# A change to a kernel

A Trainium2 kernel in raw Bass. Each change is traced through the code before it is run; then its result is given, and at the end why.

## The inputs

From the reference program:

~~~python
D_MODEL = 1024
BATCH = 1
SEQ = 512
DEPTH = 2
DEC_BATCH = 1
DEC_SEQ = 32
PAST_LEN = 256
CHUNK = 64
HEAD_DIM = 64
N_HEADS_A = 8
N_HEADS_B = 8
WIDTH_A = N_HEADS_A * HEAD_DIM
WIDTH_B = N_HEADS_B * HEAD_DIM
MIX_WIDTH = WIDTH_A + WIDTH_B
IDX_HEADS = 8
IDX_DIM = 64
TOPK_MAX = 256
Q_BLOCK = 128
N_BUCKETS = 32
T5_MAX_DISTANCE = 128
D_FF = 2816
CONV_WIDTH = 3
EPS = 1e-6
PROJ_SPLITS = (WIDTH_A, WIDTH_A, WIDTH_A, WIDTH_B, WIDTH_B, WIDTH_B, IDX_HEADS * IDX_DIM, IDX_DIM, IDX_HEADS)
PROJ_WIDTH = 3 * WIDTH_A + 3 * WIDTH_B + IDX_HEADS * IDX_DIM + IDX_DIM + IDX_HEADS
kernel_name = "hybrid_stickbreaking_dsa_convffn_step"
_drawn_inputs = setup_inputs
def setup_inputs(seed: int = 0) -> dict:
    key = jax.random.key(seed)
    ks = jax.random.split(key, 20)
    f32 = jnp.float32
    nrm = lambda k, shape, s=1.0: jax.random.normal(k, shape, f32) * s
    return {
        "x_prompt": nrm(ks[0], (BATCH, SEQ, D_MODEL)),
        "x_sample": nrm(ks[1], (DEC_BATCH, DEC_SEQ, D_MODEL)),
        "cache_a_k": nrm(ks[2], (DEPTH, DEC_BATCH, PAST_LEN, N_HEADS_A, HEAD_DIM)),
        "cache_a_v": nrm(ks[3], (DEPTH, DEC_BATCH, PAST_LEN, N_HEADS_A, HEAD_DIM)),
        "cache_b_k": nrm(ks[4], (DEPTH, DEC_BATCH, PAST_LEN, N_HEADS_B, HEAD_DIM)),
        "cache_b_v": nrm(ks[5], (DEPTH, DEC_BATCH, PAST_LEN, N_HEADS_B, HEAD_DIM)),
        "cache_idx_k": nrm(ks[6], (DEPTH, DEC_BATCH, PAST_LEN, IDX_DIM)),
        "state_ffn_conv": nrm(ks[7], (DEPTH, DEC_BATCH, CONV_WIDTH - 1, 2 * D_FF)),
        "rel_bias": nrm(ks[8], (N_BUCKETS, N_HEADS_B), 0.5),
        "norm1": 1.0 + nrm(ks[9], (DEPTH, D_MODEL), 0.01),
        "w_in": nrm(ks[10], (DEPTH, D_MODEL, PROJ_WIDTH), D_MODEL ** -0.5),
        "q_norm": 1.0 + nrm(ks[11], (DEPTH, HEAD_DIM), 0.01),
        "k_norm": 1.0 + nrm(ks[12], (DEPTH, HEAD_DIM), 0.01),
        "w_out": nrm(ks[13], (DEPTH, MIX_WIDTH, D_MODEL), MIX_WIDTH ** -0.5),
        "norm2": 1.0 + nrm(ks[14], (DEPTH, D_MODEL), 0.01),
        "w_up": nrm(ks[15], (DEPTH, D_MODEL, 2 * D_FF), D_MODEL ** -0.5),
        "conv_w": nrm(ks[16], (DEPTH, CONV_WIDTH, 2 * D_FF), CONV_WIDTH ** -0.5),
        "conv_b": nrm(ks[17], (DEPTH, 2 * D_FF), 0.01),
        "w_down": nrm(ks[18], (DEPTH, D_FF, D_MODEL), D_FF ** -0.5),
    }
def setup_inputs(seed=0):
    import zlib
    import numpy as np
    out = dict(_drawn_inputs(seed))
    spreads = {}
    factors = {'q_norm': 8.0, 'k_norm': 6.074, 'norm2': 3.924, 'conv_b': 4.445}
    for name, (base, spread) in spreads.items():
        noise = np.random.default_rng([zlib.crc32(name.encode()), seed]).standard_normal(out[name].shape)
        drawn = base * np.exp(spread * noise) if base else spread * noise
        out[name] = __import__('jax').numpy.asarray(drawn.astype(out[name].dtype))
    for name, factor in factors.items():
        out[name] = (out[name] * factor).astype(out[name].dtype)
    return out
~~~

## The kernel

This version passes the check below. Parts that the changes do not touch are left out, as marked.

~~~python
from contextlib import ExitStack
import math
import numpy as np
import concourse.bass as bass
from concourse import mybir
F32 = mybir.dt.float32
F32R = mybir.dt.float32r
BF16 = mybir.dt.bfloat16
ALU = mybir.AluOpType
ACT = mybir.ActivationFunctionType
P = 128
DM, SEQ, DEPTH, DEC, PAST = 1024, 512, 2, 32, 256
CHUNK, HD, NH, IDX_HEADS = 64, 64, 8, 8
DFF = 2816
EPS = 1e-6
N_BUCKETS, T5_MAX = 32, 128
TOK = SEQ + DEC
HALF = TOK // 2
KT = DM // P
PAIRS = NH // 2
QB = SEQ // P
KS = PAST + DEC
# ... lines 23 to 26 left out
PARTS = [8, 8, FT - 16]
UFT = 2 * FT
# ... lines 29 to 35 left out
LINE = 640
# ... lines 37 to 39 left out
WOFF = [sum((b + 1) * P for b in range(c)) for c in range(QB + 1)]
def t5_bucket_of(rel):
    half, exact = N_BUCKETS // 2, N_BUCKETS // 4
# ... lines 43 to 49 left out
def constants():
    k, q = np.arange(P)[:, None], np.arange(P)[None, :]
    ident = (k == q)
# ... lines 53 to 60 left out
class Events:
    def __init__(self, sem, keys, by=1):
        by_layer = keys if isinstance(keys, dict) else {l: keys for l in range(DEPTH)}
        self.sem = sem
# ... lines 65 to 69 left out
        self.total = len(self.nth) * by
    def at(self, layer, key):
        return self.nth[(layer, key)]
    def last(self, layer, key):
# ... lines 74 to 80 stand in the diff
    turn, leave = [("T", "av", PAIRS - 1), ("T", "ak", 0)], []
    def take():
        half = halves.pop(0)
        if half[3] == 1:
            leave.append(("E", *half[1:3]))
        return [half]
# ... lines 87 to 101 left out
    bq, bk, bv = product("bq", 0), product("bk", 0), product("bv", 3)
# ... lines 103 to 107 left out
def b_phase():
    extra = {i: [] for i in range(len(B_TILES) + 2)}
    late = {i: [] for i in range(len(B_TILES) + 2)}
    for p in range(1, PAIRS):
        i = 2 * QB * (p - 1) - 1
        halves = product("bq", p)
        if p > 1:
# ... lines 115 to 124 stand in the diff
        extra[i + 6] += [("Y", "bk", p)]
        extra[i + 6] += [("M", "bk", p)]
        extra[i + 7] += [("W", "bk", p)]
        extra[i + 8] += [("T", "bk", p)]
    extra[1] += [("T", "bk", 0)]
    n = len(B_TILES)
    for i in range(9):
        late[2 * i + 1] += [("TOPK", 1)]
    for j in range(KT // 2):
        extra[25 + j] += [("O", j)]
# ... lines 135 to 151 stand in the diff
    halves = product("ik", 0)
    q_halves = product("iq", 0)
    norm = [("R", 1), ("Y", "R", 1), ("M", "R", 1), ("E", "ik", 0)]
    s = [("LK", "i"), halves[0], halves[1], ("LG",)]
    s += [q_halves[0]] + norm + [q_halves[1]] if l == 0 else norm + q_halves
    s += [("E", "iq", 0)]
    s += product("iq", 1) + [("E", "iq", 1), ("kci",), ("LK", "a"), ("T", "ik", 0), ("IDX", 0)]
# ... lines 159 to 173 left out
    for part, n in enumerate(PARTS):
# ... lines 175 to 183 left out
        last = part == len(PARTS) - 1
# ... lines 185 to 212 left out
        for st in body:
# ... lines 214 to 227 left out
def trunk(nc, io, out):
# ... lines 229 to 246 left out
    with ctx:
        def sb(name, shape, dt=F32):
            return ctx.enter_context(nc.sbuf_tensor(name, shape, dt))
# ... lines 250 to 263 left out
        act_hi = sb("act_hi", [P, PARTS[0], TOK], F32R)
        act_lo = sb("act_lo", [P, PARTS[0], TOK], F32R)
        strip = sb("strip", [P, NH, SEQ])
        bias_s = sb("bias_s", [P, 2, KS])
# ... lines 268 to 274 stand in the diff
        q_smp = sb("q_smp", [P, PAIRS, 2, DEC])
        ks_t = {"a": sb("ksa_t", [P, PAIRS, KS]), "b": sb("ksb_t", [P, PAIRS, KS])}
        vs_nat = {"a": sb("vsa", [P, SKB, NH * HD]), "b": sb("vsb", [P, SKB, NH * HD])}
        cache = sb("cache", [P, 2, NH * HD])
        excl = sb("excl", [P, WOFF[QB]], BF16)
        excl_s = sb("excl_s", [DEC, KS], BF16)
# ... lines 281 to 283 left out
        ident, ones, head_ones, anti = (cf[:, i, :] for i in range(4))
        neg_tri_r, neg_ones_r = cr[:, 0, :], cr[:, 1, :]
        neg_tri, neg_ones = neg_tri_r.bitcast(F32), neg_ones_r.bitcast(F32)
        ident_b, causal_b, rep_b = (cb[:, i, :] for i in range(3))
        with ExitStack() as same:
# ... lines 289 to 295 stand in the diff
        sq = sb("sq", [P, 2, TOK])
        nraw = sb("nraw", [P, TOK])
        rows = sb("rows", [P, QB, P])
# ... lines 299 to 301 left out
        qk_gain = sb("qk_gain", [P, 2])
        par = sb("par", [P, 6, UFT])
        top8 = sb("top8", [P, QB - 1, 8])
        stat = sb("stat", [P, 4, 4])
# ... lines 306 to 317 left out
        g_ps = [ctx.enter_context(nc.psum_tensor(f"g_ps{i}", [P, 2, 512], F32)) for i in range(2)]
        a_pair = [ctx.enter_context(nc.psum_tensor(f"a_ps{i}", [P, 2, 512], F32)) for i in range(2)]
        a_ps = [a_pair[i // 2][:, i % 2, :] for i in range(4)]
# ... lines 321 to 324 left out
        def ev(name, keys, by=1):
            return Events(sem(name), keys, by)
# ... lines 327 to 354 left out
        kc_done = ev("kc_done", ["i", "a", "b"])
# ... lines 356 to 361 left out
        i_full = ev("i_full", itiles)
        i_relu = ev("i_relu", itiles)
        i_add = ev("i_add", itiles)
        tk_done = ev("tk_done", ["p", "s"])
# ... lines 366 to 376 left out
        o_full = ev("o_full", [("a", p) for p in range(PAIRS)] + [("a", "s")] + [("b", p) for p in range(PAIRS)] + [("b", "s")])
        o_out = ev("o_out", [("a", p) for p in range(PAIRS)] + [("a", "s")] + [("b", p) for p in range(PAIRS)] + [("b", "s")])
        btiles = B_TILES
# ... lines 380 to 386 stand in the diff
        o_hi = ev("o_hi", list(range(KT)))
        o_split = ev("o_split", list(range(KT)))
        c_tap = ev("c_tap", [(n, f) for f in range(FT) for n in ("ua", "ug")])
        c_done = ev("c_done", [(n, f) for f in range(FT) for n in ("ua", "ug")])
        silu = ev("silu", list(range(FT)))
        a_prod = ev("a_prod", list(range(FT)))
        a_hi = ev("a_hi", list(range(FT)))
# ... lines 394 to 412 left out
        def halves(ap):
            return ap.rearrange("p (a b) -> p a b", a=2)
# ... lines 415 to 421 left out
        def unit_source(l, n):
            kind, i = units[n]
            if kind in ("wo",):
                src = io["w_out"][l][:, i * P:(i + 1) * P]
            elif kind == "ua":
                src = io["w_up"][l][:, i * P:(i + 1) * P]
            elif kind == "ug":
                src = io["w_up"][l][:, DFF + i * P:DFF + (i + 1) * P]
            elif kind == "wd":
                part, m = divmod(i, KT)
                r0 = sum(PARTS[:part]) * P
                src = io["w_down"][l][r0:r0 + PARTS[part] * P, m * P:(m + 1) * P]
            else:
# ... lines 435 to 437 left out
                src = io["w_in"][l][:, at + i * P:at + i * P + w]
            return src.rearrange("(k p) c -> p k c", p=P)
        q_use = [("iq", p) for p in range(PAIRS)] + [("aq", p) for p in range(PAIRS)] + [("bq", p) for p in range(PAIRS)]
        k_use = [("ik", 0)] + [("ak", p) for p in range(PAIRS)] + [("bk", p) for p in range(PAIRS)]
        def q_slot(kind, p):
            return q_use.index((kind, p)) % 2
        def k_slot(kind, p):
# ... lines 445 to 451 stand in the diff
        def z_view(c):
            bank, off = [(0, 0), (1, 0), (2, 0), (1, COLS[1])][c]
            return a_ps[bank][:, off:off + COLS[c]]
        def w_view(t, c):
            off = [0, 512, 1024, 512 + COLS[1]][c]
            return t[:, off:off + COLS[c]]
        ZB = [(0, 512), (512, 512), (1024, 256)]
# ... lines 459 to 471 stand in the diff
            bank, off = [(0, 0), (1, 0), (2, 0), (1, COLS[1])][c]
            return a_wts(e, bank)[:, off:off + COLS[c]]
        def prob_f(j):
            return prob[:].rearrange("p a b -> p (a b)")[:, 0:TOK] if j % 2 == 0 else nraw[:]
# ... lines 476 to 480 left out
        def x_high(act, which, j):
            act.activation(prob_f(j), x_t[:, j, :], ACT.Copy, scale=gains[:, which - 1, j:j + 1])
            act.drain()
            act.activation(h_hi[:, j, :], prob_f(j), ACT.Copy).then_inc(xg_done.sem, 1)
# ... lines 485 to 509 left out
        def b_width(t):
            return KS if t[0] == "s" else (t[1] + 1) * P
# ... lines 512 to 635 left out
                        sp.wait_ge(r_done.sem, r_done.last(l, ("bk", PAIRS - 1)))
                    sp.dma_start(gains[:], io["gains"][l]).then_inc(gains_in.sem, 16)
                    sp.dma_start(qk_gain[:], io["qk_gain"][l]).then_inc(gains_in.sem, 16)
# ... lines 639 to 687 left out
        def _(act):
# ... lines 689 to 694 left out
            for l, st in steps:
# ... lines 696 to 725 left out
                        act.wait_ge(g_full.sem, g_full.at(l, ("N", *sq_keys[i - 2][1:])))
# ... lines 727 to 736 left out
                elif k == "T":
# ... lines 738 to 758 left out
                    else:
# ... lines 760 to 765 left out
                        else:
                            act.activation(rows[:], g[:, 0, :].rearrange("p (t c) -> p t c", t=QB), ACT.Copy)
                            ins = act.activation(rows_s[:], g[0:DEC, 1, 0:P], ACT.Copy)
# ... lines 769 to 771 left out
                elif k == "IDX":
                    for b in range(1, IB):
                        for e in range(2):
                            key = (st[1], b, e)
                            i = itiles.index(key)
                            n, w, nq = idx_shape(b)
# ... lines 778 to 789 left out
                elif k == "AP":
                    h = st[1]
                    for j in (1, 2, 0):
                        o, w = ZB[j][0], SPLIT_W[j]
                        act.wait_ge(a_sp.sem, a_sp.at(l, (h, j)))
                        if h == 0 and j == 1:
                            if l:
                                act.wait_ge(g_full.sem, g_full.last(l, ("G", "wd", 3 * KT - 1)))
                        act.activation(sp_hi[:, o:o + w], work[:, o:o + w], ACT.Copy).then_inc(s_hi.sem, 1)
                elif k == "AX":
# ... lines 800 to 803 left out
                    elif h == 0 and l:
                        act.wait_ge(o_full.sem, o_full.last(l, ("b", "s")))
                        act.wait_ge(a_prod.sem, a_prod.last(l, FT - 1))
                    for j, (o, w) in enumerate(ZB):
                        ins = act.activation(a_wts(h, j), a_ps[j][:, 0:w], ACT.Exp)
                    ins.then_inc(a_w.sem, 1)
                elif k == "ASZ":
                    for j, (r, o, w) in enumerate(((P, 0, 512), (DEC, 512, 256))):
# ... lines 812 to 814 left out
                        act.activation(work[0:r, o:o + w], work[0:r, o:o + w], ACT.Ln, bias=one_c[0:r, 0:1]).then_inc(a_ln.sem, 1)
                elif k == "ASS":
                    act.wait_ge(as_full.sem, as_full.at(l, "s"))
                    act.wait_ge(o_full.sem, o_full.at(l, ("a", PAIRS - 1)))
                    act.activation(wts[:, 0:512], a_ps[0][:, 0:512], ACT.Exp)
                    act.activation(wts[0:DEC, 512:768], a_ps[1][0:DEC, 0:256], ACT.Exp).then_inc(a_w.sem, 1)
                elif k == "BX":
# ... lines 822 to 845 stand in the diff
                    act.wait_ge(o_out.sem, o_out.at(l, ("a" if j < PAIRS else "b", "s")))
                    if j == 0:
                        act.wait_ge(tk_done.sem, tk_done.at(l, "s"))
                    if j == PAIRS:
                        act.wait_ge(v_out.sem, v_out.at(l, "b"))
                    act.activation(o_high(j), o_t[:, j, :], ACT.Copy).then_inc(o_hi.sem, 1)
# ... lines 852 to 864 left out
                elif k == "F":
# ... lines 866 to 880 left out
                    for lo, src in ((0, cbuf["ua"][:, 0:SEQ]), (SEQ, cbuf["ua"][:, SEQ + 2:U - 2])):
                        ins = act.activation(act_hi[:, j, lo:lo + (SEQ if lo == 0 else DEC)], src, ACT.Copy)
                    ins.then_inc(a_hi.sem, 1)
                elif k == "tail":
# ... lines 885 to 887 left out
                    ins = act.activation(tail_nat[:], g[0:UFT, 0, :].rearrange("p (a c) -> p a c", a=4), ACT.Copy)
# ... lines 889 to 907 left out
        def _(pe):
# ... lines 909 to 921 left out
            for l, st in steps:
# ... lines 923 to 972 left out
                elif k == "kc":
                    pe.wait_ge(cache_in[st[1]].sem, cache_in[st[1]].at(l, "k"))
                    for p in range(PAIRS):
                        for t in range(2):
                            mm = pe.transpose(g[:, p // 2, (p % 2) * 256 + t * P:(p % 2) * 256 + (t + 1) * P], cache[:, t, p * P:(p + 1) * P], ident)
                    mm.then_inc(g_full.sem, 1)
                elif k == "kci":
                    pe.wait_ge(cache_in["i"].sem, cache_in["i"].at(l, "k"))
                    for t in range(2):
                        mm = pe.transpose(g[:, 0, t * P:(t + 1) * P], cache[:, t, 0:P], ident)
                    mm.then_inc(g_full.sem, 1)
                elif k == "R":
# ... lines 985 to 991 left out
                    for a in range(2):
                        mm = pe.matmul(a_ps[a][:, 0:HALF], ones, sq[:, 1, a * HALF:(a + 1) * HALF], start=True, stop=True)
                    mm.then_inc(r_full.sem, 1)
                elif k == "N":
                    st = ("S", *st[1:])
                    pe.wait_ge(sq_done.sem, sq_done.at(l, st))
                    for a in range(2):
                        mm = pe.matmul(g[:, a, 0:HALF], head_ones, sq_slot(st)[:, a * HALF:(a + 1) * HALF], start=True, stop=True)
                    mm.then_inc(g_full.sem, 1)
                elif k == "T":
                    kind, p = st[1], st[2]
                    if kind == "bk":
                        pe.wait_ge(r_done.sem, r_done.at(l, ("bk", p)))
# ... lines 1005 to 1007 left out
                    src = rows_source(kind, p)[0:c]
                    for t in range(QB):
                        pe.transpose(g[:, 0, t * P:t * P + c], src[:, t * P:(t + 1) * P], ident[0:c, 0:c])
                    pe.transpose(g[0:DEC, 1, 0:c], src[:, SEQ:TOK], ident[0:c, 0:c]).then_inc(g_full.sem, 1)
                elif k == "tail":
                    pe.wait_ge(a_hi.sem, a_hi.at(l, FT - 1))
                    for j in range(4):
                        mm = pe.transpose(g[0:UFT, 0, j * P:(j + 1) * P], tails[:, j, :], ident)
                    mm.then_inc(g_full.sem, 1)
                elif k == "IDX":
                    p = st[1]
                    pe.wait_ge(e_done.sem, e_done.at(l, ("E", "iq", p)))
                    if p == 0:
                        pe.wait_ge(ikdup.sem, ikdup.at(l, "i"))
                        pe.wait_ge(kc_done.sem, kc_done.at(l, "i"))
                        if l:
                            pe.wait_ge(o_out.sem, o_out.last(l, ("b", "s")))
                        pe.wait_ge(v_done.sem, v_done.at(l, ("R", 1)))
                        if l:
                            pe.wait_ge(g_free[3].sem, g_free[3].last(l, slot_last[(3, l - 1)]))
                    for b in range(1, IB):
                        q0, w, nq = idx_shape(b)
                        for e in range(2):
                            i = itiles.index((p, b, e))
                            r = slice(e * HD, (e + 1) * HD)
# ... lines 1033 to 1039 stand in the diff
                    pe.wait_ge(e_done.sem, e_done.at(l, ("E", "ak", p)))
                    if h == 0:
                        pe.wait_ge(i_relu.sem, i_relu.at(l, itiles[-1]))
# ... lines 1043 to 1052 stand in the diff
                    h = st[1]
                    pe.wait_ge(a_sp.sem, a_sp.at(l, (h, 1)))
                    last = w_view(work, QB - 1)
                    pe.matmul(z_view(3), neg_tri, last, start=False, stop=False, skip_group_check=True)
                    for c in (2, 1, 0):
                        pe.wait_ge(s_hi.sem, s_hi.at(l, (h, c)))
                        z = z_view(c)
# ... lines 1060 to 1063 left out
                    for c in (2, 1, 0):
# ... lines 1065 to 1069 left out
                        for d in range(c, QB - 1):
                            mask = neg_tri_r if d == c else neg_ones_r
                            mm = pe.matmul(z[:, (d - c) * P:], mask, w_view(sp_lo, d), start=False, stop=(c == 0 and d == QB - 2), skip_group_check=True)
                    mm.then_inc(as_full.sem, 1)
                elif k == "flip":
                    i = st[1]
                    b, w = bias_tiles[i]
                    if i == 0:
                        pe.wait_ge(pro_line, 16 * (2 * NH + 1))
# ... lines 1079 to 1092 left out
                elif k in ("ASZ", "ASS", "ASV"):
                    zs = [a_ps[0][:, 0:256], a_ps[0][:, 256:512], a_ps[1][0:DEC, 0:256]]
                    if k == "ASZ":
                        pe.wait_ge(a_w.sem, a_w.at(l, NH - 1))
                        pe.wait_ge(kc_done.sem, kc_done.at(l, "a"))
# ... lines 1098 to 1103 left out
                        for h in range(NH):
                            mm = pe.matmul(zs[2][:, h * DEC:(h + 1) * DEC], ident_b[0:DEC, 0:DEC], causal_b[0:DEC, 0:DEC], start=False, stop=False, skip_group_check=True)
                        mm.then_inc(az_full.sem, 1)
                    elif k == "ASS":
# ... lines 1108 to 1114 left out
                        pe.matmul(zs[2], neg_tri[0:DEC, 0:DEC], sps[2], start=False, stop=True, skip_group_check=True).then_inc(as_full.sem, 1)
                    else:
                        pe.wait_ge(a_w.sem, a_w.at(l, "s"))
                        pe.wait_ge(o_out.sem, o_out.at(l, ("a", PAIRS - 1)))
                        for p in range(PAIRS):
                            for kb in range(SKB):
                                r, o = (P, kb * 256) if kb < 2 else (DEC, 512)
# ... lines 1122 to 1162 stand in the diff
                        pe.wait_ge(bt_out.sem, bt_out.at(l, (2 * st[1] + 1, QB - 1)))
                        v_product(pe, l, "b", st[1])
                    else:
                        pe.wait_ge(bt_out.sem, bt_out.at(l, ("s", 1)))
                        pe.wait_ge(vcache_in["b"].sem, vcache_in["b"].at(l, "v"))
                        pe.wait_ge(o_out.sem, o_out.at(l, ("b", PAIRS - 1)))
                        for p in range(PAIRS):
                            for kb in range(SKB):
                                r = P if kb < 2 else DEC
                                o = (p // 2) * 384 + kb * P + (p % 2) * 64
                                mm = pe.matmul(a_ps[3][:, p * 64:(p + 1) * 64], vs_nat["b"][0:r, kb, p * P:(p + 1) * P], wts[0:r, o:o + 64],
                                               start=(kb == 0), stop=(kb == SKB - 1))
                        mm.then_inc(o_full.sem, 1)
        @block.vector
        def _(dve):
# ... lines 1178 to 1184 stand in the diff
            dve.drain()
            dve.memset(excl[0:CHUNK, CHUNK:P], -BIG)
            dve.drain()
            dve.sem_inc(pro_set, 1)
            topk = [topk_rounds(dve, l) for l in range(DEPTH)]
            for l, st in steps:
# ... lines 1191 to 1198 left out
                elif k == "kc":
                    dve.wait_ge(g_full.sem, g_full.at(l, st))
                    if l:
                        dve.wait_ge(o_full.sem, o_full.last(l, (st[1], "s")))
# ... lines 1203 to 1206 left out
                    dve.sem_inc(kc_done.sem, 1)
                    freed(dve, l, st)
                elif k == "kci":
                    dve.wait_ge(g_full.sem, g_full.at(l, st))
                    if l:
                        dve.wait_ge(i_full.sem, i_full.last(l, itiles[-1]))
                    dve.tensor_copy(iks_t[:, 0:PAST], gslot(l, st)[:, 0, 0:PAST])
                    dve.drain()
                    dve.sem_inc(kc_done.sem, 1)
# ... lines 1216 to 1228 left out
                elif k == "X":
                    if st == ("X", 2, 0):
                        dve.wait_ge(g_full.sem, g_full.at(l, ("N", "bk", PAIRS - 1)))
# ... lines 1232 to 1241 left out
                    if st == ("X", 1, 0):
                        dve.wait_ge(r_full.sem, r_full.last(l, ("R", 2)))
                    squares(dve, st[2])
                elif k == "M":
# ... lines 1246 to 1250 left out
                    if st[1] == "R":
                        dve.scalar_tensor_tensor(rstd[:], va[:], 1.5, vb[:], ALU.add, ALU.mult)
                    else:
                        dve.scalar_tensor_tensor(vb[:], va[:], 1.5, vb[:], ALU.add, ALU.mult)
                    dve.drain()
                    if st[1] == "R":
                        dve.sem_inc(r_done.sem, 1)
                elif k == "W":
# ... lines 1259 to 1274 stand in the diff
                        dve.drain()
                        dve.tensor_copy(ks_t["b"][:, p, PAST:KS], k_t[:, k_slot("bk", p), SEQ:TOK])
                    dve.drain()
                    dve.sem_inc(r_done.sem, 1)
                elif k == "E":
                    kind, p = st[1], st[2]
                    dve.wait_ge(g_full.sem, g_full.at(l, ("G", kind, p)))
# ... lines 1282 to 1290 stand in the diff
                                if l:
# ... lines 1292 to 1298 stand in the diff
                        elif p >= 2:
                            dve.wait_ge(g_full.sem, g_full.at(l, ("T", kind, p - 2)))
                        elif kind == "av":
                            dve.wait_ge(x_split.sem, x_split.at(l, ("X", 1, KT - 1)))
                        else:
                            dve.wait_ge(g_full.sem, g_full.at(l, ("T", "av", PAIRS - 2 + p)))
                        c = HD + IDX_HEADS if kind == "ik" else P
                        dst = rows_source(kind, p)[0:c]
                        dve.tensor_tensor(halves(dst), gview(l, ("G", kind, p), c), halves(rstd[0:c, :]), ALU.mult)
                        dve.drain()
                        if kind == "ik":
                            if l:
                                dve.wait_ge(i_full.sem, i_full.last(l, itiles[-1]))
# ... lines 1312 to 1319 left out
                            dve.wait_ge(sq_done.sem, sq_done.at(l, sq_keys[sq_keys.index(("S", kind, p)) - 1]))
# ... lines 1321 to 1324 left out
                    else:
                        col = p if kind == "ua" else FT + p
                        u = ubuf[kind]
                        if p == 0:
                            dve.wait_ge(r_done.sem, r_done.at(l, ("R", 2)))
                            dve.wait_ge(bt_out.sem, bt_out.at(l, ("s", 1)))
# ... lines 1331 to 1360 left out
                elif k == "IDX":
                    for b in range(1, IB):
                        for e in range(2):
                            key = (st[1], b, e)
                            i = itiles.index(key)
                            q0, w, nq = idx_shape(b)
# ... lines 1367 to 1372 left out
                            dst = score_of(b)
# ... lines 1374 to 1383 left out
                elif k == "AZ":
# ... lines 1385 to 1388 left out
                    else:
                        if l:
                            dve.wait_ge(c_done.sem, c_done.last(l, ("ug", FT - 1)))
                    for j in (1, 2, 0):
                        o, w = ZB[j]
                        dve.tensor_scalar(work[:, o:o + w], a_ps[j][:, 0:w], ZCAP, None, ALU.min).then_inc(a_min.sem, 1)
                elif k == "AP":
                    h = st[1]
                    for j in (1, 2, 0):
                        o, w = ZB[j]
                        dve.wait_ge(a_ln.sem, a_ln.at(l, (h, j)))
                        dve.tensor_tensor(work[:, o:o + w], work[:, o:o + w], a_ps[j][:, 0:w], ALU.max).then_inc(a_sp.sem, 1)
                    dve.wait_ge(s_hi.sem, s_hi.at(l, (h, 0)))
                    dve.tensor_tensor(sp_lo[:, 0:SPLIT_W[0]], work[:, 0:SPLIT_W[0]], sp_hi[:, 0:SPLIT_W[0]].bitcast(F32), ALU.subtract).then_inc(s_lo0.sem, 1)
                elif k == "ASZ":
                    dve.wait_ge(az_full.sem, az_full.at(l, "s"))
                    dve.wait_ge(as_full.sem, as_full.at(l, NH - 1))
                    views = ((P, 0, 512, a_ps[0]), (DEC, 512, 256, a_ps[1]))
                    for j, (r, o, w, z) in enumerate(views):
                        dve.tensor_scalar(work[0:r, o:o + w], z[0:r, 0:w], ZCAP, None, ALU.min).then_inc(a_min.sem, 1)
                elif k == "ASP":
                    views = ((P, 0, 512, a_ps[0]), (DEC, 512, 256, a_ps[1]))
                    for j, (r, o, w, z) in enumerate(views):
                        dve.wait_ge(a_ln.sem, a_ln.at(l, ("s", j)))
                        dve.tensor_tensor(work[0:r, o:o + w], work[0:r, o:o + w], z[0:r, 0:w], ALU.max).then_inc(a_sp.sem, 1)
                elif k == "ASV":
                    o_evac(dve, l, "a", "s")
# ... lines 1416 to 1439 stand in the diff
                    j = st[1]
                    dve.wait_ge(o_hi.sem, o_hi.at(l, j))
                    dve.tensor_tensor(act_hi[:, j, :], o_t[:, j, :], o_high(j).bitcast(F32), ALU.subtract).then_inc(o_split.sem, 1)
        @block.gpsimd
        def _(pool):
            for l, st in steps:
# ... lines 1446 to 1455 left out
                elif k == "AP":
                    h = st[1]
                    for j in (1, 2):
# ... lines 1459 to 1469 stand in the diff
        ("p_ik", (DEPTH, 1, SEQ, HD)), ("p_conv", (DEPTH, 1, 2, 2 * DFF)),
        ("s_ak", (DEPTH, 1, DEC, NH, HD)), ("s_av", (DEPTH, 1, DEC, NH, HD)),
        ("s_bk", (DEPTH, 1, DEC, NH, HD)), ("s_bv", (DEPTH, 1, DEC, NH, HD)),
        ("s_ik", (DEPTH, 1, DEC, HD)), ("s_conv", (DEPTH, 1, 2, 2 * DFF))]
def kernel(**inputs):
# ... lines 1475 to 1486 left out
    for name, a in data.items():
        arrays["in_" + name] = a
        io[name] = nc.dram_tensor("in_" + name, a.shape, mybir.dt.from_np(a.dtype), kind="ExternalInput").ap()
# ... lines 1490 to 1502 left out
~~~

## The check

Each version is built for the chip and then run in the instruction-level simulator with its race detector on. The run must end, and the outputs must be finite and agree with the reference within bounds. A version can fail by a data race, a semaphore race, a deadlock, NaN or inf, wrong values, a read of memory that it has not written, or a refusal by the build. The simulator fills memory that was never written with NaN and refuses most reads of bytes that still belong to an earlier tile.

## Change 1, to the kernel above

~~~diff
--- before.py
+++ after.py
@@ -74,7 +74,7 @@
         return self.nth[(layer - 1, key)]
 def product(kind, i):
     return [("G", kind, i, 0), ("G", kind, i, 1)]
-B_TILES = [(h, b) for h in range(NH) for b in range(QB)] + [("s", 0), ("s", 1)]
+B_TILES = [(2 * p + e, b) for p in range(PAIRS) for b in range(QB) for e in range(2)] + [("s", 0), ("s", 1)]
 def a_phase():
     fill = [("aq", 1), ("ak", 1), ("aq", 2), ("ak", 2), ("aq", 3), ("ak", 3), ("bv", 0), ("bv", 1), ("bv", 2)]
     halves = [half for u in fill for half in product(*u)]
@@ -115,10 +115,8 @@
             late[i - 1] += [halves[0]]
         extra[i + 1] += [halves[1], ("E", "bq", p)]
         late[i + 1] += [("S", "bq", p)]
-        late[i + 2] += [("N", "bq", p)]
         halves = product("bk", p)
-        extra[i + 3] += [halves[0], ("Y", "bq", p)]
-        extra[i + 3] += [("M", "bq", p)]
+        extra[i + 3] += [halves[0], ("N", "bq", p), ("Y", "bq", p), ("M", "bq", p)]
         extra[i + 4] += [("W", "bq", p), halves[1], ("E", "bk", p)]
         late[i + 4] += [("S", "bk", p)]
         late[i + 5] += [("N", "bk", p)]
@@ -135,17 +133,15 @@
     extra[n - 1] += [("G", "wo", 0, 0)]
     extra[n] += [("G", "wo", 1, 0)]
     s = []
-    for i in range(n + 2):
-        if i <= n:
-            s += [("BL", i)]
-        s += extra[i]
-        if i >= 3 and B_TILES[i - 3][1] == QB - 1 and B_TILES[i - 3][0] % 2:
-            s += [("BV", B_TILES[i - 3][0] // 2)]
-        if i >= 2:
-            s += [("BT", i - 2)]
-        if i < n:
-            s += [("BX", i)]
-        s += late[i]
+    for j in range(n // 2 + 1):
+        if j < n // 2:
+            s += [("BL", j), ("BX", 2 * j), ("BX", 2 * j + 1), ("BR", j)]
+        s += extra[2 * j]
+        if j >= 2 and B_TILES[2 * j - 4][1] == QB - 1:
+            s += [("BV", (j - 2) // QB)]
+        if j:
+            s += [("BT", 2 * j - 2), ("BT", 2 * j - 1)]
+        s += late[2 * j] + extra[2 * j + 1] + late[2 * j + 1]
     s += [("BV", "s")]
     return s
 def layer_steps(l):
@@ -268,7 +264,7 @@
         raw = sb("raw", [P, RAW, KT, P])
         w_hi = sb("w_hi", [P, SPLIT, KT, P], F32R)
         w_lo = sb("w_lo", [P, SPLIT, KT, P], F32R)
-        q_pad = sb("q_pad", [P, 2, 2, TOK])
+        q_t = sb("q_t", [P, 2, TOK])
         k_t = sb("k_t", [P, 2, TOK])
         ik_t = sb("ik_t", [P, TOK])
         iks_t = sb("iks_t", [P, KS])
@@ -289,7 +285,7 @@
             work = same.enter_context(nc.sbuf_tensor("work", [P, WOFF[QB]], F32))
         sp_lo = sb("sp_lo", [P, WOFF[QB]], F32R)
         wts = sb("wts", [P, WOFF[QB]])
-        prob = sb("prob", [P, 2, SEQ])
+        prob = sb("prob", [P, 4, SEQ])
         rstd = sb("rstd", [P, TOK])
         va = sb("va", [P, TOK])
         vb = sb("vb", [P, TOK])
@@ -380,7 +376,7 @@
         bl_full = ev("bl_full", btiles)
         b_max = ev("b_max", btiles)
         b_exp = ev("b_exp", btiles)
-        b_rcp = ev("b_rcp", btiles)
+        b_rcp = ev("b_rcp", list(range(len(btiles) // 2)))
         b_nrm = ev("b_nrm", btiles)
         bt_full = ev("bt_full", btiles)
         bt_out = ev("bt_out", btiles)
@@ -445,7 +441,7 @@
             return k_use.index((kind, p)) % 2
         def rows_source(kind, p):
             if (kind, p) == ("bv", PAIRS - 1):
-                return spare[:, 256:256 + TOK]
+                return spare[:, 0:TOK]
             if kind in ("av", "bv"):
                 return (nraw, vb)[p % 2][:]
             return k_t[:, k_slot(kind, p), :]
@@ -459,13 +455,18 @@
         SPLIT_W = [512, COLS[1], 256]
         sp_hi = act_hi[:, PAIRS:KT, :].rearrange("p a b -> p (a b)")
         def relu_of(i):
-            return prob[:, i % 4, :] if i % 4 < 2 else work[:, (i % 4 - 2) * SEQ:(i % 4 - 1) * SEQ]
+            return prob[:, i % 4, :]
         spare = o_t[:, PAIRS:KT, :].rearrange("p a b -> p (a b)")[:, WOFF[QB]:]
         def a_wts(h, j):
             o, w = ZB[j]
             if h % 2 == 0:
                 return wts[:, o:o + w]
-            return prob[:, j, :] if j < 2 else spare[:, 0:w]
+            return prob[:, j, 0:w]
+        def bt_bank(i):
+            t = btiles[i]
+            if t[0] != "s" and t[1] < 2:
+                return a_ps[2][:, (i % 2) * 256:(i % 2) * 256 + 256]
+            return a_ps[2 + i % 2]
         def pair_weights(w, e, c):
             if w == "b":
                 return w_view((wts, work)[e], c)
@@ -822,24 +823,25 @@
                     i = st[1]
                     w = b_width(btiles[i])
                     act.wait_ge(b_max.sem, b_max.at(l, btiles[i]))
-                    if i >= 2:
-                        act.wait_ge(bt_full.sem, bt_full.at(l, btiles[i - 2]))
-                    act.activation(prob[:, i % 2, 0:w], a_ps[i % 2][:, 0:w], ACT.Exp,
+                    if i >= 4:
+                        act.wait_ge(bt_full.sem, bt_full.at(l, btiles[i - 4]))
+                    act.activation(prob[:, i % 4, 0:w], a_ps[i % 2][:, 0:w], ACT.Exp,
                                    bias=stat[:, i % 4, 1:2], accum_out=stat[:, i % 4, 2:3]).then_inc(b_exp.sem, 1)
                 elif k == "BT":
                     t = btiles[st[1]]
+                    src = bt_bank(st[1])
                     act.wait_ge(bt_full.sem, bt_full.at(l, t))
                     if t[0] == "s":
-                        act.activation(wts[:, t[1] * 384:t[1] * 384 + 256], a_ps[2][:, 0:256], ACT.Copy)
-                        act.activation(wts[0:DEC, t[1] * 384 + 256:t[1] * 384 + 384], a_ps[2][0:DEC, 256:384], ACT.Copy).then_inc(bt_out.sem, 1)
+                        act.activation(wts[:, t[1] * 384:t[1] * 384 + 256], src[:, 0:256], ACT.Copy)
+                        act.activation(wts[0:DEC, t[1] * 384 + 256:t[1] * 384 + 384], src[0:DEC, 256:384], ACT.Copy).then_inc(bt_out.sem, 1)
                     else:
                         b = t[1]
                         n = min(b + 1, QB - 1)
                         dest = (wts, work)[t[0] % 2]
                         dst = dest[:].rearrange("p (c q) -> p c q", q=P)[:, b:b + 3 * (n - 1) + 1:3, :]
-                        ins = act.activation(dst, a_ps[2][:, 0:n * P].rearrange("p (c q) -> p c q", q=P), ACT.Copy)
+                        ins = act.activation(dst, src[:, 0:n * P].rearrange("p (c q) -> p c q", q=P), ACT.Copy)
                         if b == QB - 1:
-                            ins = act.activation(w_view(dest, b), a_ps[2][:, b * P:(b + 1) * P], ACT.Copy)
+                            ins = act.activation(w_view(dest, b), src[:, b * P:(b + 1) * P], ACT.Copy)
                         ins.then_inc(bt_out.sem, 1)
                 elif k == "O":
                     j = st[1]
@@ -1033,7 +1035,7 @@
                             if i >= 4:
                                 pe.wait_ge(i_relu.sem, i_relu.at(l, itiles[i - 4 + (1 - e)]))
                             keys = ik_t[r, 0:w] if b < QB else iks_t[r, 0:w]
-                            pe.matmul(a_ps[i % 4][0:nq, 0:w], q_pad[r, q_slot("iq", p), e, q0:q0 + nq], keys, start=True, stop=True).then_inc(i_full.sem, 1)
+                            pe.matmul(a_ps[i % 4][0:nq, 0:w], q_t[r, q_slot("iq", p), q0:q0 + nq], keys, start=True, stop=True).then_inc(i_full.sem, 1)
                 elif k == "AZ":
                     h = st[1]
                     p, e = divmod(h, 2)
@@ -1043,10 +1045,13 @@
                         pe.wait_ge(pro_turned, len(bias_tiles))
                     else:
                         pe.wait_ge(a_w.sem, a_w.at(l, h - 1))
-                    ks = k_t[:, k_slot("ak", p), :]
+                    r = slice(e * HD, (e + 1) * HD)
+                    ks, q = k_t[r, k_slot("ak", p), :], q_t[r, q_slot("aq", p), :]
                     for c in range(QB):
                         z = z_view(c)
-                        pe.matmul(z, ks[:, c * P:(c + 1) * P], q_pad[:, q_slot("aq", p), e, c * P:SEQ], start=(c < 3), stop=False, skip_group_check=True)
+                        pe.matmul(z, ks[:, c * P:(c + 1) * P], q[:, c * P:SEQ], start=(c < 3), stop=False, skip_group_check=True)
+                    for c in range(QB):
+                        z = z_view(c)
                         mm = pe.matmul(z[:, 0:P], ident_b, causal_b, start=False, stop=False, skip_group_check=True)
                     mm.then_inc(az_full.sem, 1)
                 elif k == "AS":
@@ -1122,41 +1127,50 @@
                                 mm = pe.matmul(a_ps[3][:, p * 64:(p + 1) * 64], vs_nat["a"][0:r, kb, p * P:(p + 1) * P], wts[0:r, o + p * 64:o + (p + 1) * 64],
                                                start=(kb == 0), stop=(kb == SKB - 1))
                         mm.then_inc(o_full.sem, 1)
-                elif k == "BL" and st[1] < len(btiles):
-                    i = st[1]
-                    t = btiles[i]
-                    h, b = t
-                    w = b_width(t)
-                    z = a_ps[i % 2][:, 0:w]
-                    if i == 0:
+                elif k == "BL":
+                    j = st[1]
+                    pair = btiles[2 * j:2 * j + 2]
+                    b = pair[0][1]
+                    w = b_width(pair[0])
+                    if j == 0:
                         pe.wait_ge(a_w.sem, a_w.at(l, "s"))
-                    if i >= 2:
-                        pe.wait_ge(b_exp.sem, b_exp.at(l, btiles[i - 2]))
-                    if t == (0, 1):
+                    else:
+                        pe.wait_ge(b_exp.sem, b_exp.at(l, btiles[2 * j - 1]))
+                    if (0, 1) in pair:
                         pe.wait_ge(tk_done.sem, tk_done.at(l, "p"))
-                    if h == "s":
+                    if pair[0][0] == "s":
+                        pe.wait_ge(kc_done.sem, kc_done.at(l, "b"))
+                        pe.wait_ge(tk_done.sem, tk_done.at(l, "s"))
+                        for half in range(2):
+                            z = a_ps[half][:, 0:w]
+                            for r in range(2):
+                                p = 2 * half + r
+                                pe.matmul(z[r * 64:(r + 1) * 64, :], q_smp[:, p, :, :], ks_t["b"][:, p, :], start=True, stop=False, skip_group_check=True)
+                            pe.matmul(z, rep_b[0:DEC, :], excl_s[:], start=False, stop=True, skip_group_check=True).then_inc(bl_full.sem, 1)
+                    else:
+                        p = pair[0][0] // 2
                         if b == 0:
-                            pe.wait_ge(kc_done.sem, kc_done.at(l, "b"))
-                            pe.wait_ge(tk_done.sem, tk_done.at(l, "s"))
-                        for r in range(2):
-                            p = 2 * b + r
-                            pe.matmul(z[r * 64:(r + 1) * 64, :], q_smp[:, p, :, :], ks_t["b"][:, p, :], start=True, stop=False, skip_group_check=True)
-                        pe.matmul(z, rep_b[0:DEC, :], excl_s[:], start=False, stop=True, skip_group_check=True).then_inc(bl_full.sem, 1)
-                    else:
-                        p, e = divmod(h, 2)
-                        if b == 0 and e == 0:
                             pe.wait_ge(r_done.sem, r_done.at(l, ("bk", p)))
-                        pe.matmul(z, q_pad[:, q_slot("bq", p), e, b * P:(b + 1) * P], k_t[:, k_slot("bk", p), 0:w], start=True, stop=False)
-                        pe.matmul(z, ident_b, excl[:, WOFF[b]:WOFF[b] + w], start=False, stop=True).then_inc(bl_full.sem, 1)
+                        for e in range(2):
+                            r = slice(e * HD, (e + 1) * HD)
+                            pe.matmul(a_ps[e][:, 0:w], q_t[r, q_slot("bq", p), b * P:(b + 1) * P], k_t[r, k_slot("bk", p), 0:w], start=True, stop=False)
+                        for e in range(2):
+                            pe.matmul(a_ps[e][:, 0:w], ident_b, excl[:, WOFF[b]:WOFF[b] + w], start=False, stop=True).then_inc(bl_full.sem, 1)
                 elif k == "BT":
                     i = st[1]
+                    if i % 2 == 0 and i:
+                        pe.wait_ge(bt_out.sem, bt_out.at(l, btiles[i - 1]))
+                    if i % 2 and btiles[i][1] == 2:
+                        p = btiles[i][0] // 2
+                        pe.wait_ge(o_out.sem, o_out.at(l, ("b", p - 1) if p else ("a", "s")))
+                    if btiles[i] == ("s", 1):
+                        pe.wait_ge(o_out.sem, o_out.at(l, ("b", PAIRS - 1)))
                     pe.wait_ge(b_nrm.sem, b_nrm.at(l, btiles[i]))
-                    if i:
-                        pe.wait_ge(bt_out.sem, bt_out.at(l, btiles[i - 1]))
                     w = b_width(btiles[i])
+                    to = bt_bank(i)
                     for c in range((w + P - 1) // P):
                         n = min(P, w - c * P)
-                        mm = pe.transpose(a_ps[2][0:n, c * P:(c + 1) * P], prob[:, i % 2, c * P:c * P + n], ident)
+                        mm = pe.transpose(to[0:n, c * P:(c + 1) * P], prob[:, i % 4, c * P:c * P + n], ident)
                     mm.then_inc(bt_full.sem, 1)
                 elif k == "BV":
                     if st[1] != "s":
@@ -1178,7 +1192,6 @@
             dve.wait_ge(pro_in, 112)
             dve.tensor_copy(cb[:], cb_f32)
             dve.tensor_copy(cr[:], cr_f32)
-            dve.memset(q_pad[:], 0.0)
             dve.memset(q_smp[:], 0.0)
             dve.memset(one_c[:], 1.0)
             dve.memset(excl[:, 0:P], 0.0)
@@ -1259,16 +1272,14 @@
                     kind, p = st[1], st[2]
                     if kind == "bq":
                         q_free(dve, l, "bq", p)
-                        for e in range(2):
-                            r = slice(e * HD, (e + 1) * HD)
-                            dve.scalar_tensor_tensor(q_pad[r, q_slot("bq", p), e, :], nraw[r, :], qk_gain[r, 0:1], vb[r, :], ALU.mult, ALU.mult)
+                        dve.scalar_tensor_tensor(q_t[:, q_slot("bq", p), :], nraw[:], qk_gain[:, 0:1], vb[:], ALU.mult, ALU.mult)
                         dve.drain()
                         if p == 1:
                             dve.wait_ge(o_full.sem, o_full.at(l, ("a", "s")))
                         for pair in (range(2) if p == 1 else [p] if p else []):
                             for e in range(2):
                                 r = slice(e * HD, (e + 1) * HD)
-                                dve.tensor_copy(q_smp[r, pair, e, :], q_pad[r, q_slot("bq", pair), e, SEQ:TOK])
+                                dve.tensor_copy(q_smp[r, pair, e, :], q_t[r, q_slot("bq", pair), SEQ:TOK])
                     else:
                         k_free(dve, l, "bk", p)
                         dve.scalar_tensor_tensor(k_t[:, k_slot("bk", p), :], nraw[:], qk_gain[:, 1:2], vb[:], ALU.mult, ALU.mult)
@@ -1282,9 +1293,7 @@
                     g = gview(l, ("G", kind, p))
                     if kind in ("iq", "aq"):
                         q_free(dve, l, kind, p)
-                        for e in range(2):
-                            r = slice(e * HD, (e + 1) * HD)
-                            dve.scalar_tensor_tensor(halves(q_pad[r, q_slot(kind, p), e, :]), g[r], HD ** -0.5, halves(rstd[r, :]), ALU.mult, ALU.mult)
+                        dve.scalar_tensor_tensor(halves(q_t[:, q_slot(kind, p), :]), g, HD ** -0.5, halves(rstd[:]), ALU.mult, ALU.mult)
                         if kind == "aq":
                             dve.drain()
                             if p == 0:
@@ -1292,7 +1301,7 @@
                                     dve.wait_ge(o_full.sem, o_full.last(l, ("b", "s")))
                             for e in range(2):
                                 r = slice(e * HD, (e + 1) * HD)
-                                dve.tensor_copy(q_smp[r, p, e, :], q_pad[r, q_slot(kind, p), e, SEQ:TOK])
+                                dve.tensor_copy(q_smp[r, p, e, :], q_t[r, q_slot(kind, p), SEQ:TOK])
                     elif kind in ("ik", "av", "bv", "ak"):
                         if kind in ("ik", "ak"):
                             k_free(dve, l, kind, p)
@@ -1416,24 +1425,23 @@
                 elif k == "AW":
                     o_evac(dve, l, "a", st[1])
                 elif k == "BL":
-                    i = st[1]
-                    if i < len(btiles):
+                    for i in (2 * st[1], 2 * st[1] + 1):
                         t = btiles[i]
                         w = b_width(t)
                         dve.wait_ge(bl_full.sem, bl_full.at(l, t))
                         if i >= 4:
                             dve.wait_ge(b_nrm.sem, b_nrm.at(l, btiles[i - 4]))
-                        else:
-                            if l:
-                                dve.wait_ge(b_nrm.sem, b_nrm.last(l, btiles[i - 4]))
+                        elif l:
+                            dve.wait_ge(b_nrm.sem, b_nrm.last(l, btiles[i - 4]))
                         bias = bias_s[:, t[1], :] if t[0] == "s" else strip[:, t[0], SEQ - w:SEQ]
                         dve.tensor_tensor_reduce(a_ps[i % 2][:, 0:w], a_ps[i % 2][:, 0:w], bias, 1.0, TAKEN, ALU.add, ALU.max, stat[:, i % 4, 0:1])
                         dve.drain()
                         dve.tensor_scalar(stat[:, i % 4, 1:2], stat[:, i % 4, 0:1], -1.0, None, ALU.mult).then_inc(b_max.sem, 1)
-                    if i:
-                        dve.wait_ge(b_exp.sem, b_exp.at(l, btiles[i - 1]))
-                        s = (i - 1) % 4
-                        dve.reciprocal(stat[:, s, 3:4], stat[:, s, 2:3]).then_inc(b_rcp.sem, 1)
+                elif k == "BR":
+                    j = st[1]
+                    dve.wait_ge(b_exp.sem, b_exp.at(l, btiles[2 * j + 1]))
+                    c = 2 * (j % 2)
+                    dve.reciprocal(stat[:, c:c + 2, 3:4], stat[:, c:c + 2, 2:3]).then_inc(b_rcp.sem, 1)
                 elif k == "BV":
                     o_evac(dve, l, "b", st[1])
                 elif k == "O":
@@ -1459,11 +1467,11 @@
                         o, w = ZB[j][0], SPLIT_W[j]
                         pool.wait_ge(s_hi.sem, s_hi.at(l, (h, j)))
                         pool.tensor_tensor(sp_lo[:, o:o + w], work[:, o:o + w], sp_hi[:, o:o + w].bitcast(F32), ALU.subtract).then_inc(s_lo.sem, 1)
-                elif k == "BL" and st[1]:
-                    i = st[1] - 1
-                    w = b_width(btiles[i])
-                    pool.wait_ge(b_rcp.sem, b_rcp.at(l, btiles[i]))
-                    pool.tensor_scalar(prob[:, i % 2, 0:w], prob[:, i % 2, 0:w], stat[:, i % 4, 3:4], 1.0, ALU.mult, ALU.mult).then_inc(b_nrm.sem, 1)
+                elif k == "BR":
+                    pool.wait_ge(b_rcp.sem, b_rcp.at(l, st[1]))
+                    for i in (2 * st[1], 2 * st[1] + 1):
+                        w = b_width(btiles[i])
+                        pool.tensor_scalar(prob[:, i % 4, 0:w], prob[:, i % 4, 0:w], stat[:, i % 4, 3:4], 1.0, ALU.mult, ALU.mult).then_inc(b_nrm.sem, 1)
 _OUT = [("y_p", (1, SEQ, DM)), ("y_s", (1, DEC, DM)),
         ("p_ak", (DEPTH, 1, SEQ, NH, HD)), ("p_av", (DEPTH, 1, SEQ, NH, HD)),
         ("p_bk", (DEPTH, 1, SEQ, NH, HD)), ("p_bv", (DEPTH, 1, SEQ, NH, HD)),
~~~

### Trace

1. Hunks in diff order.
   - `B_TILES`: tiles now run pair, block, head, so tile i has e = i % 2. There are 32 prompt tiles plus two sample tiles, n = 34.
   - `b_phase`: ("N","bq",p) moves to `extra[i + 3]`. The loop goes by tile pairs j = 0..17 with a new step `BR`.
   - `q_pad` [P,2,2,TOK] becomes `q_t` [P,2,TOK], and `prob` grows from two slots to four.
   - `b_rcp` is counted per pair. `rows_source` for bv 3 becomes `spare[:, 0:TOK]`. `relu_of` and odd-head `a_wts` move into `prob`. `bt_bank` is new, over PSUM banks a_ps[2] and a_ps[3].
   - ACT: `BX` uses `prob[:, i % 4]`, `BT` reads `bt_bank`.
   - PE: IDX, AZ and BL use 64-row slices of q_t. The `BT` waits are redrawn.
   - DVE: the q_pad memset is gone, `W` and `E` write whole q_t, BL handles two tiles, BR does one reciprocal over two stat slots. Pool: BR normalises two tiles.

2. Step list. extra and late hold indices 0..35, and the loop reaches extra[35] at j = 17. BV appears at j = 5, 9, 13, 17, where `B_TILES[2 * j - 4]` is tile 6, 14, 22, 30, all b = 3. (j-2)//4 gives 0, 1, 2, 3. BT of tiles 6 and 7 is emitted at j = 4, before BV 0 at j = 5. W of bk p sits at extra[8p-2], in step 4p-1, ahead of BL 4p. For bq p, S stays at late[i+1] and N follows at extra[i+3]. No index is skipped.

3. Space and ranges. q_t saves 8704 - 4352 = 4352 bytes per partition, and prob adds 2·512·4 = 4096, so the total falls. spare starts at column 1280 of 4·544 = 2176, leaving 896, and 0:544 fits. Its old first user, a_wts j = 2, is now in prob.

4. Is q_t without zero padding still right? AZ takes both `k_t[r, ...]` and `q_t[r, ...]` on the same 64 rows, so the other head is absent from the sum. q_smp keeps its own memset and half-row copies. BL does the same with e = 0 into bank 0 and e = 1 into bank 1. The Trainium skill's PSUM page warns of different row tiles in one bank; here the two heads go to different banks, so that hazard is not met.

5. AZ accumulation after the split loop. c = 0, 1, 2 start banks 0, 1, 2. c = 3 lands at columns 384:512 of bank 1 without start, where c = 1's start left the bits clear, so it overwrites. The causal adds follow. The sums are unchanged.

6. prob slots. BX 0..3 have no bt_full wait in this layer. Earlier readers are head 7's weight matmuls on PE and the relu adds on DVE. BX waits `b_max`, DVE waits `bl_full`, and PE issues BL after the A-phase matmuls. That chain covers both. From i = 4, `bt_full.at(l, btiles[i - 4])` covers reuse: BX 12 waits for BT 8.

7. stat and BR. Pair j uses slots 2(j%2) and 2(j%2)+1. The reciprocal waits for b_exp of tile 2j+1, later on the same ACT queue than tile 2j. Pool waits for b_rcp of pair j. DVE's next write to slot i % 4 waits for b_nrm(i-4). Ordered at j = 0, 2 and 16.

8. BL reuse of banks 0 and 1: j > 0 waits b_exp of tile 2j-1, the last reader of bank 1 and later on the same ACT queue than tile 2j-2, the last reader of bank 0. DVE on bank 0 can run while PE finishes bank 1, which is a different bank.

9. Deadlock question. PE in step j needs b_nrm of pair j-1 for BT and bt_out(2j-3), both from step j-1. BT 13 (p = 1, b = 2) waits o_out of ("b",0), which DVE produces at j = 5; BT 13 is at j = 7. BT 33 waits o_out of ("b",3) from BV 3, emitted just before it. No cycle shows in the printed lines. q_free and k_free are left out.

10. Bank 3 is shared by b >= 2 odd tiles and BV output. Tile 5 waits o_out ("a","s"), tile 13 waits ("b",0), tile 33 waits ("b",3). BV p waits bt_out of (2p+1, 3), so ACT has left bank 3 by then.

11. Bank 2 with b < 2. `bt_bank` returns `a_ps[2][:, (i % 2) * 256:(i % 2) * 256 + 256]`, so tiles 0 and 1 both lie in bank 2, columns 0:256 and 256:512. PE's ACT-side wait is `if i % 2 == 0 and i:`, so only even tiles wait for bt_out(i-1). Trip i = 0: PE transposes into columns 0:128 and increments bt_full. ACT's `act.wait_ge(bt_full.sem, ...)` then passes and ACT reads those columns. Trip i = 1: b = 0, so the o_out test on b == 2 does not apply. Only b_nrm of tile 1 is waited for, and PE writes bank 2, columns 256:384.

12. Does another edge order ACT's read of tile 0 before PE's write of tile 1? b_nrm(1) comes from Pool, after b_rcp of pair 0, after b_exp(1). ACT's BX 1 stands before BT 0 in ACT's queue, so that edge says nothing about BT 0's copy. No printed line orders the two. The removed `if i: pe.wait_ge(bt_out...)` was the line that did.

13. Is disjoint column range enough? The Trainium skill's PSUM page says a TensorE write and a ScalarE read in the same bank and 32-partition quadrant collide whatever the columns, and that the guard must be by bank and quadrant. Both accesses cover all 128 partitions. Tiles 2 and 3 (b = 1) repeat it: ACT reads 0:256 while PE writes 256:512. So do tiles 8 to 11 and each later pair. At b >= 2 the two heads use banks 2 and 3, so no conflict there.

14. Even tiles stay safe: tile 2 waits bt_out(1), so PE does not overwrite bytes that ACT still reads. The fault is thus bank overlap, not byte overlap.

15. Ranking. The unordered PE write and ACT read of bank 2 at tiles 0 and 1 is the one fault found, met at the first block of the B phase in layer 0. Values would be right if the bank overlap went unreported, which leaves some chance of passing. The forecast is a PSUM bank conflict.

Verdict before the run: it fails with a data race (chance of passing: 30 in 100).

### Result

The version failed with a data race.

~~~text
PsumBankConflict: PSUM bank conflict (core 0): Activation READ(a_ps1) and the earlier PE WRITE(a_ps1) both use PSUM bank 6, partitions 0-31, and nothing orders them: the earlier instruction is PE instruction #1634 and engine Activation is only synchronized with PE instructions through #1633.
Prior Instruction I-5457 :  PE Matmult wait:S[b_nrm]>=2 out=[dt.float32@a_ps1_set+256:[[1024, 128], [1, 128]]] in=[dt.float32@cf_set:[[512, 128], [1, 128]], dt.float32@prob_set+512:[[2048, 128], [1, 128]]] start_tensor_calc=True stop_tensor_calc=True is_transpose=True tile_size=(128, 128) tile_position=(0, 0)  update:S[bt_full]++1
Current Instruction I-1225 : ACT Activation wait:S[bt_full]>=1 out=[dt.float32@wts_set:[[1280, 128], [1, 128]]] in=[dt.float32@a_ps1_set:[[1024, 128], [1, 128]], 0, 1, 0] func=ActivationFunctionType.Copy  update:S[bt_out]++1
~~~

## Trying a fix

Steps 11 to 13 found it: the PE write #1634 at `a_ps1_set+256` is tile 1, unordered with tile 0's Activation read in bank 6. The copy must wait for both transposes; waiting on ACT keeps the paired half-bank writes that `bt_bank` introduced.

~~~diff
--- before.py
+++ after.py
@@ -831,5 +831,6 @@
                     t = btiles[st[1]]
                     src = bt_bank(st[1])
-                    act.wait_ge(bt_full.sem, bt_full.at(l, t))
+                    shared = t[0] != "s" and t[1] < 2
+                    act.wait_ge(bt_full.sem, bt_full.at(l, btiles[st[1] | 1] if shared else t))
                     if t[0] == "s":
                         act.activation(wts[:, t[1] * 384:t[1] * 384 + 256], src[:, 0:256], ACT.Copy)
~~~

For b < 2 ACT reads bank 2 only after both heads' transposes, and the next even tile waits for the odd tile's `bt_out`, so neither direction overlaps. The new wait closes no cycle: the odd transpose needs only `b_nrm`, whose `BX` stands earlier in ACT's queue. No count or space changes. The remaining risk is a later fault hidden so far, likely in the left-out `q_free` or `k_free` waits or in layer 1. Chance of passing: 77 in 100.

The patched version passed the check.

The pass confirms that the missing order in `a_ps[2]`, the message's bank 6, was the fault the check met, and shows no other behind it; the patched version was not run on a chip. The patch cures it. The cause's "must wait for both transposes" is too strong: a PE wait on `bt_out` before odd tiles with b < 2, by the line `if i % 2 == 0 and i:`, would also do. With the patch the even copy can no longer start before the odd tile's `b_nrm` and transpose.

## Why change 1 failed

The deciding rule, from the Trainium skill's PSUM page, goes by bank and 32-partition quadrant, so disjoint columns do not help. Before the change tiles shared `a_ps[2]` too, but each transpose waited for ACT's copy of the one before.

A chip would be harmed whenever the two overlap in time: that page says a TensorE write against a ScalarE read raises `PSUM_COLLISION` and mostly corrupts the read (not run).

The trace in hindsight. Steps 11 to 13 decided it, with the right banks, columns and removed wait. Step 15's "Values would be right if the bank overlap went unreported" holds for the simulator, where the bytes are disjoint. It need not hold for a chip: the PSUM page says colliding readers mostly get wrong data, near the edge of the overlap window even without the error raised.

Step 9 left `q_free` and `k_free` open, and step 10 places the BV output in bank 3 although `v_product` is left out; step 6's relu readers are also partly unprinted. The patched version keeps all of this code and passes, which settles deadlock, space and values for the simulator.

To carry over. When two PSUM tiles are packed into one bank and the per-tile wait becomes a per-pair wait, check that the read of the first half is ordered against the write of the second half, since the guard goes by bank and quadrant, not by column. The same holds for any two accesses by different engines to one bank and quadrant, reads and writes alike.
